# A change to a kernel

A Trainium2 kernel in Tile. Each change is traced through the code before it is run; then its result is given, and at the end why.

## The inputs

From the reference program:

~~~python
D_MODEL = 1024
BATCH = 1
SEQ = 512
DEPTH = 2
CHUNK = 64
Q_BLOCK = 128
EPS = 1e-6
MLA_HEADS = 6
MLA_Q_RANK = 256
MLA_KV_RANK = 128
MLA_NOPE = 64
MLA_ROPE = 32
MLA_V = 64
ROPE_THETA = 10000.0
DIFF_HEADS = 6
DIFF_QK = 32
DIFF_V = 2 * DIFF_QK
CH_HEADS = 4
CH_HD = 64
CH_LEFT = 8
CH_BAND = (CH_LEFT + 1) * CHUNK
REL_MAX = 256
N_REL = REL_MAX + CHUNK
MLA_WIDTH = MLA_HEADS * MLA_V
DIFF_WIDTH = DIFF_HEADS * DIFF_V
CH_WIDTH = CH_HEADS * CH_HD
MIX_WIDTH = MLA_WIDTH + DIFF_WIDTH + CH_WIDTH
IN_MLA = MLA_Q_RANK + MLA_KV_RANK + MLA_ROPE
IN_DIFF = 2 * DIFF_HEADS * 2 * DIFF_QK + DIFF_HEADS * DIFF_V
IN_CH = 3 * CH_WIDTH
IN_WIDTH = IN_MLA + IN_DIFF + IN_CH
D_FF = 2816
CONV_W = 3
DEPTH_2 = 1
N_HEADS_ATTN = 8
HEAD_DIM = 64
D_ATTN = N_HEADS_ATTN * HEAD_DIM
D_SSM = D_MODEL // 2
SSM_GROUP = 16
N_SSM_GROUPS = D_SSM // SSM_GROUP
SSM_STATE = 64
DT_MIN = 1e-3
DT_MAX = 1e-1
N_EXPERT_GROUPS = 4
EXPERTS_PER_GROUP = 8
TOP_K = 2
D_EXPERT = D_MODEL // 4
def setup_inputs(seed=0):
    out = dict(first_inputs(seed))
    for name, value in second_inputs(seed + 1).items():
        if name != "x":
            out[name + "_2"] = value
    return out
def setup_inputs(seed=0):
    import zlib
    import numpy as np
    out = dict(_drawn_inputs(seed))
    spreads = {}
    factors = {'mla_q_norm': 3.001,
     'mla_kv_norm': 2.957,
     'diff_norm': 3.172,
     'mla_out_norm': 2.887,
     'chunk_out_norm': 4.49,
     'norm_mix_g_2': 2.827,
     'q_norm_g_2': 7.855,
     'k_norm_g_2': 5.667,
     'ssm_A_re_2': 64.0,
     'ssm_B_im_2': 2.765,
     'ssm_C_re_2': 2.673,
     'b_router_group_2': 29.057,
     'b_router_expert_2': 8.0,
     'ssm_C_im_2': 2.835,
     'norm_ffn_g_2': 3.905}
    for name, (base, spread) in spreads.items():
        noise = np.random.default_rng([zlib.crc32(name.encode()), seed]).standard_normal(out[name].shape)
        drawn = base * np.exp(spread * noise) if base else spread * noise
        out[name] = __import__('jax').numpy.asarray(drawn.astype(out[name].dtype))
    for name, factor in factors.items():
        out[name] = (out[name] * factor).astype(out[name].dtype)
    return out
~~~

## The kernel

This version passes the check below. Parts that the changes do not touch are left out, as marked.

~~~python
import math
from contextlib import ExitStack
import numpy as np
import concourse.bass as bass
import concourse.tile as tile
from concourse import mybir
F32 = mybir.dt.float32
F32R = mybir.dt.float32r
BF16 = mybir.dt.bfloat16
I32 = mybir.dt.int32
AF = mybir.ActivationFunctionType
OP = mybir.AluOpType
AX = mybir.AxisListType
PSUM = bass.MemoryType.PSUM
DRAM = bass.MemoryType.DRAM
S = 512
D = 1024
KD = 8
EPS = 1e-6
NEG = -1e30
LAYERS = 2
DFF = 2816
KF = DFF // 128
QOFF = [0, 128, 384, 768]
QW = 1280
ROPE_INV = [
# ... lines 27 to 32 left out
_C = {}
_o = 0
for _n, _w in (("ident", 128), ("ones", 128), ("mchunk", 128), ("mcausal", 128), ("half", 2),
               ("inv", 1), ("sgn", 1), (None, 0),
               ("hsgn", 1), ("hneg", 1), ("iota", 64), ("npow", 16), ("dmask", 128)):
    if _n is None:
        NCST = _o
# ... lines 40 to 42 left out
NALL = _o
NSLOT = 512
NHB = 20
def _constants():
    c = np.zeros((128, NALL), np.float32)
    i = np.arange(128)
    def put(name, a):
        o, w = _C[name]
        c[:, o:o + w] = a
    put("ident", np.eye(128))
    put("ones", 1.0)
    put("mchunk", np.where((i[None, :] // 64) <= (i[:, None] // 64), 0.0, NEG))
    put("mcausal", np.where(i[None, :] <= i[:, None], 0.0, NEG))
    put("half", np.stack([i < 64, i >= 64], 1))
    inv = np.zeros((128, 1))
    sgn = np.ones((128, 1))
    for r in range(64):
        inv[64 + r, 0] = ROPE_INV[r % 16]
        if 32 <= r < 48:
            sgn[64 + r, 0] = -1.0
    put("inv", inv)
    put("sgn", sgn)
    put("hsgn", np.where(i < 64, 1.0, -1.0)[:, None])
    put("hneg", np.where(i < 64, -1.0, 1.0)[:, None])
    put("iota", np.arange(64)[None, :])
    put("npow", np.concatenate([np.arange(7, -1, -1), np.arange(1, 9)])[None, :])
    put("dmask", (i[:, None] >= 112) & ((i[None, :] % 16) == i[:, None] - 112))
    return c
_M = {}
# ... lines 72 to 75 left out
NMC = _o
def _moe_constants():
    c = np.zeros((128, NMC), np.float32)
    i = np.arange(128)
    def put(name, a):
        o, w = _M[name]
        c[:, o:o + w] = a
    put("ltri", i[:, None] < i[None, :])
    put("i4", np.arange(4))
    put("i8", np.arange(8))
    put("i32", np.arange(32))
    put("thr", np.repeat(np.arange(1, 4), 32) * 128.0 + 0.5)
    put("te", np.tile(np.arange(32), 3))
    put("tj", np.repeat(np.arange(1, 4), 32))
    put("pn", i[:, None] + 1)
    rows = np.zeros((128, 4, 2, 4), np.int32)
    t = 128 * np.arange(4)[None, :] + i[:, None]
# ... lines 93 to 97 left out
def _mtiles(w, cols):
    k = w.shape[0] // 128
    n = len(cols) // 128
    a = w[:, np.asarray(cols)]
    return np.ascontiguousarray(a.reshape(k, 128, n, 128).transpose(2, 1, 0, 3)).reshape(n, 128, k * 128)
def _cols(v):
    return np.ascontiguousarray(v.reshape(-1, 128).T)
SP1 = {"attn": 0, "mq": 8, "mkv": 10, "diff": 11, "mout": 14, "cout": 17, "ffn": 19, "cw": 27, "cb": 27 + 132}
NSP1 = 27 + 132 + 44
SP2 = {"fin": 0, "mix": 8, "ffn": 16, "qg": 24, "kg": 25, "bf": 26}
NSP2 = 27
def _host(inp):
    f = {k: np.asarray(v) for k, v in inp.items()}
    a = {"cst": _constants()}
    a["xT"] = np.ascontiguousarray(f["x"][0].T).reshape(KD, 128, S)
    a["pos"] = f["positions"].astype(np.int32).reshape(1, S)
    r = np.arange
    wp, wu, wo1, wo2, wfi, wfo, sp, tb = [], [], [], [], [], [], [], []
# ... lines 116 to 167 left out
    a["sp2"] = np.concatenate([
        _cols(f["final_norm"]), _cols(f["norm_mix_g_2"][0]), _cols(f["norm_ffn_g_2"][0]),
        np.tile(f["q_norm_g_2"][0], 2)[:, None], np.tile(f["k_norm_g_2"][0], 2)[:, None], bf], 1)
    def two(x, y):
        return np.concatenate([x, y], 0)
    ar, ai = f["ssm_A_re_2"][0].T, f["ssm_A_im_2"][0].T
    br, bi = (f[n][0].transpose(1, 0, 2).reshape(64, 512) for n in ("ssm_B_re_2", "ssm_B_im_2"))
    cr, ci = (f[n][0].transpose(2, 0, 1).reshape(64, 512) for n in ("ssm_C_re_2", "ssm_C_im_2"))
    a["ssa"] = np.concatenate([two(ar, ar), two(ai, ai)], 1)
    a["ssb"] = np.stack([two(br, bi), two(bi, br), two(cr, ci), two(ci, cr)])
    a["mcst"], a["mrow"] = _moe_constants()
    wr = np.concatenate([f["w_router_group_2"][0], f["w_router_expert_2"][0], np.zeros((D, 92), np.float32)], 1)
    a["wr"] = _mtiles(wr, r(128))
    a["br"] = np.concatenate([f["b_router_group_2"][0], f["b_router_expert_2"][0]]).reshape(1, 36)
    a["gffn"] = f["norm_ffn_g_2"].reshape(1, D)
    gu = np.concatenate([f["w_expert_gate_2"][0], f["w_expert_up_2"][0]], 2).reshape(32, 2, 4, 128, 512)
    dn = f["w_expert_down_2"][0].reshape(32, 1, 2, 128, 1024)
    a["we"] = np.concatenate([gu.transpose(0, 1, 3, 2, 4).reshape(32, 2, 128, 2048),
                              dn.transpose(0, 1, 3, 2, 4).reshape(32, 1, 128, 2048)], 1)
    a["ssdt"] = f["ssm_log_dt_2"].reshape(1, 32)
    a["ssd"] = f["ssm_D_2"].reshape(1, 512)
    return a
BUFS = {"xs": 4, "sqa": 1, "PT": 8, "xh": 4, "xl": 4, "ud": 4, "fd": 1, "xrd": 1, "tab": 1, "yb": 1, "ld": 1, "Bd": 1, "hld": 10, "vd": 5}
class K:
    def __init__(self, tc, A, out, stop=None, dbg=None):
        self.tc, self.nc, self.A, self.out = tc, tc.nc, A, out
        self.stop, self.dbg = stop, dbg
        self.n = 0
    def T(self, pool, shape, dt, tag):
        self.n += 1
        return pool.tile(shape, dt, tag=tag, name=f"{tag}_{self.n}", bufs=BUFS.get(tag))
    def run(self):
        nc, tc = self.nc, self.tc
        with ExitStack() as c:
            e = c.enter_context
            self.cp = e(tc.tile_pool(name="cp", bufs=1))
            self.dr = e(tc.tile_pool(name="dr", bufs=2, space=DRAM))
            self.pacc = e(tc.tile_pool(name="pacc", bufs=3, space=PSUM))
            self.ps = e(tc.tile_pool(name="ps", bufs=2, space=PSUM))
            self.pt = e(tc.tile_pool(name="pt", bufs=2, space=PSUM))
            self.po = e(tc.tile_pool(name="po", bufs=1, space=PSUM))
            self.smp = e(tc.tile_pool(name="smp", bufs=6))
            self.late = ExitStack()
            with ExitStack() as c2:
                e = c2.enter_context
                self.wfp = e(tc.tile_pool(name="wfp", bufs=3))
                self.wsp = e(tc.tile_pool(name="wsp", bufs=2))
                self.xp = e(tc.tile_pool(name="xp", bufs=2))
                self.rp = e(tc.tile_pool(name="rp", bufs=1))
                self.hb = e(tc.tile_pool(name="hb", bufs=NHB))
                self.spp = e(tc.tile_pool(name="spp", bufs=2))
                self.vp = e(tc.tile_pool(name="vp", bufs=1))
# ... lines 220 to 225 left out
    def psum(self, pool, tag, shape=(128, 512)):
        return self.T(pool, list(shape), F32, tag)
    def split(self, hi, lo, src, scale=None):
        nc = self.nc
        if scale is None:
            nc.scalar.activation(hi, src, AF.Copy)
            nc.vector.tensor_tensor(lo, src, hi.bitcast(F32), op=OP.subtract)
        else:
            nc.scalar.activation(hi, src, AF.Copy, scale=scale)
            nc.vector.scalar_tensor_tensor(lo, src, scale, hi.bitcast(F32), op0=OP.mult, op1=OP.subtract)
    def mm3(self, out, lh, rh, start, stop):
        mm = self.nc.tensor.matmul
        mm(out, lh[0], rh[0], start=start, stop=False)
        mm(out, lh[0], rh[1], start=False, stop=False)
        self.last_mm = mm(out, lh[1], rh[0], start=False, stop=stop).ins
    def weights(self, src):
        nc = self.nc
        n = src.shape[-1]
        w = self.T(self.wfp, [128, 1024], F32, "w")[:, :n]
        nc.sync.dma_start(w, src)
        hi = self.T(self.wsp, [128, 1024], F32R, "wh")[:, :n]
        lo = self.T(self.wsp, [128, 1024], F32R, "wl")[:, :n]
        self.split(hi, lo, w)
        return hi, lo
    def proj(self, w, o, h, acc, first=True, last=True):
        n = len(h)
        for k in range(n):
            c = slice(o + 128 * k, o + 128 * k + 128)
            self.mm3(acc, (w[0][:, c], w[1][:, c]), h[k], first and k == 0, last and k == n - 1)
    def newton(self, v, n):
# ... lines 256 to 266 left out
        return y
    def tok_sums(self, sqs, rhs, n):
        pt = self.psum(self.pt, "t")
        for t in range(4):
            for i, sq in enumerate(sqs):
                self.nc.tensor.matmul(pt[:, n * t:n * t + n], sq[:, 128 * t:128 * t + 128], rhs,
                                      start=i == 0, stop=i == len(sqs) - 1)
        return pt[:, :4 * n]
    def rstd(self, sqs, width, scale=None):
        nc = self.nc
        pt = self.tok_sums(sqs, self.c("ones")[:, 0:1], 1)
        v = self.T(self.smp, [128, 8], F32, "nv")[:, :4]
        nc.vector.tensor_scalar(v, pt, 1.0 / width, EPS, op0=OP.mult, op1=OP.add)
        y = self.newton(v, 4)
        if scale is not None:
            y2 = self.T(self.smp, [128, 8], F32, "ny")[:, :4]
            nc.vector.tensor_scalar(y2, y, scale, None, op0=OP.mult)
            y = y2
        return y
    def bcast(self, y):
        pt = self.psum(self.pt, "t")
        for t in range(4):
            self.nc.tensor.matmul(pt[:, 128 * t:128 * t + 128], y[:, t:t + 1].to_broadcast([128, 128]),
                                  self.c("ident"), start=True, stop=True)
        return pt
    def bcast_sb(self, y, tag="R"):
        pt = self.bcast(y)
        r = self.T(self.rp, [128, 512], F32, tag)
        self.nc.scalar.copy(r, pt)
        return r
    def c(self, name):
        o, w = _C[name]
        if o >= NCST:
            return self.cst2[:, o - NCST:o - NCST + w]
        return self.cst[:, o:o + w]
    def setup(self):
        nc, A, cp = self.nc, self.A, self.cp
        self.cst = self.T(cp, [128, NCST], F32, "cst")
        self.sp = self.T(self.spp, [128, NSP1], F32, "sp")
# ... lines 306 to 314 left out
        self.CS = self.T(cp, [128, 512], F32, "CS")
        self.Bd = self.T(self.dr, [6, 128, QW], F32, "Bd")
    def tables(self):
        nc, A, cp = self.nc, self.A, self.cp
        with self.tc.tile_pool(name="st", bufs=1) as st:
            pi = self.T(st, [128, 512], I32, "pi")
            nc.gpsimd.dma_start(pi, A["pos"].to_broadcast([128, 512]))
            pf = self.T(st, [128, 512], F32, "pf")
            nc.vector.tensor_copy(pf, pi)
            qi = self.T(st, [128, 4], I32, "qi")
            nc.gpsimd.dma_start(qi, A["pos"].rearrange("a (t p) -> p (a t)", p=128))
            posq = self.T(st, [128, 4], F32, "posq")
            nc.vector.tensor_copy(posq, qi)
            nc.vector.tensor_scalar(posq, posq, -1.0, None, op0=OP.mult)
            R = slice(64, 128)
            ang = self.T(st, [128, 512], F32, "ang")
            nc.vector.tensor_scalar(ang[R], pf[R], self.c("inv")[R], None, op0=OP.mult)
            kk = self.T(st, [128, 512], F32, "kk")
            nc.vector.tensor_scalar(kk[R], ang[R], 1.0 / (2 * math.pi), 12582912.0, op0=OP.mult, op1=OP.add)
            nc.vector.tensor_scalar(kk[R], kk[R], 12582912.0, None, op0=OP.subtract)
            self.reduce_2pi(ang[R], kk[R])
            q = slice(64, 96)
            nc.scalar.activation(ang[q], ang[q], AF.Abs)
            nc.vector.tensor_scalar(ang[q], ang[q], -1.0, math.pi / 2, op0=OP.mult, op1=OP.add)
            nc.vector.tensor_scalar(ang[R], ang[R], math.pi, -math.pi, op0=OP.min, op1=OP.max)
            nc.scalar.activation(self.CS[R], ang[R], AF.Sin, scale=self.c("sgn")[R])
            dist = self.T(st, [128, QW], F32, "dist")
            for t in range(4):
                n = 128 * (t + 1)
                nc.scalar.activation(dist[:, QOFF[t]:QOFF[t] + n], pf[:, :n], AF.Abs, bias=posq[:, t:t + 1])
            for h in range(6):
                B = self.T(st, [128, QW], F32, f"B{h % 2}")
                nc.vector.tensor_scalar(B, dist, -(2.0 ** (-8.0 * (h + 1) / 6)) * 32.0 ** 0.5, None, op0=OP.mult)
                nc.gpsimd.dma_start(self.Bd[h], B)
            z = self.T(st, [128, 256], F32, "z")
            nc.gpsimd.memset(z, 0.0)
            self.vt = []
            self.vi = 0
            for i in range(2):
                t = []
                for a in "hl":
                    v = self.T(self.vp, [128, 4, 192], F32R, f"v{a}{i}")
                    nc.vector.tensor_copy(v[:, :, 64:128], z.rearrange("p (a b) -> p a b", a=4))
                    t.append(v)
                self.vt.append(t)
    def reduce_2pi(self, x, k):
        nc = self.nc
        rest = 2 * math.pi
        for bits in (2, 9, 17, None):
            if bits is None:
                p = float(np.float32(rest))
            else:
                p = math.floor(rest * 2.0 ** bits) / 2.0 ** bits
                rest -= p
            nc.vector.scalar_tensor_tensor(x, k, -p, x, op0=OP.mult, op1=OP.add)
    def x_in(self):
        nc, A = self.nc, self.A
        self.xd = [A["xT"][m] for m in range(KD)]
        self.hn = []
        for m in range(KD):
            x = self.T(self.xp, [128, 512], F32, "xs")
            nc.sync.dma_start(x, self.xd[m])
            self.h_tile(x, m, self.sp[:, SP1["attn"] + m:SP1["attn"] + m + 1])
    def h_tile(self, x, m, gain):
        nc = self.nc
        if m == 0:
            self.sqacc = self.T(self.xp, [128, 512], F32, "sqa")
            nc.scalar.activation(self.sqacc, x, AF.Square)
        else:
            sq = self.T(self.xp, [128, 512], F32, "sq")
            nc.scalar.activation(sq, x, AF.Square)
            nc.vector.tensor_tensor(self.sqacc, self.sqacc, sq, op=OP.add)
        hi = self.T(self.hb, [128, 512], F32R, "hb")
        lo = self.T(self.hb, [128, 512], F32R, "hb")
        self.split(hi, lo, x, scale=gain)
        self.hn.append((hi, lo))
    def x_new(self, x, m, gain, xd):
        self.nc.sync.dma_start(xd, x)
        self.h_tile(x, m, gain)
    def xdram(self):
        d = self.T(self.dr, [KD, 128, 512], F32, "xd")
        return [d[m] for m in range(KD)]
    def pv(self, E, vt, hd, o):
        nc = self.nc
        groups = [[(0, 0)], [(1, 0), (3, 384)], [(2, 0)]]
        PT = {}
        for g in groups:
            bank = self.psum(self.pt, "t")
            w = 0
            for kt, off in g:
                for qt in range(kt, 4):
                    c = off + 128 * (qt - kt)
                    nc.tensor.transpose(bank[:, c:c + 128], E[:, QOFF[qt] + 128 * kt:QOFF[qt] + 128 * kt + 128], self.c("ident"))
                    w = max(w, c + 128)
            hi = self.T(self.ap, [128, 512], F32R, "PT")
            lo = self.T(self.ap, [128, 512], F32R, "PT")
            self.split(hi[:, :w], lo[:, :w], bank[:, :w])
            for kt, off in g:
                n = 512 - 128 * kt
                PT[kt] = (hi[:, off:off + n], lo[:, off:off + n])
        vh, vl = vt
        s = slice(64 * hd, 64 * hd + 128)
        for i, kt in enumerate((0, 1, 3, 2)):
            self.mm3(o[:, 128 * kt:512], (vh[:, kt, s], vl[:, kt, s]), PT[kt],
                     hd == 0 and i == 0, hd == 1 and i == 3)
    def vtile(self, src, parts):
        nc = self.nc
        i = self.vi
        self.vi = (i + 1) % len(self.vt)
        hi, lo = self.vt[i]
        bank = self.psum(self.pt, "t")
        bv = bank.rearrange("p (k b c) -> p k b c", k=4, b=2)
        ident = self.c("ident")
        for b, (a, p) in enumerate(zip(src, parts)):
            for k in range(4):
                n = p.stop - p.start
                if n == 128:
                    nc.tensor.transpose(bank[:, 128 * k:128 * k + 128], a[:, 128 * k:128 * k + 128], ident)
                else:
                    nc.tensor.transpose(bv[:, k, b, :], a[p, 128 * k:128 * k + 128], ident[p, p])
        dh = hi.rearrange("p k (b c) -> p k b c", b=3)[:, :, 0:3:2, :]
        dl = lo.rearrange("p k (b c) -> p k b c", b=3)[:, :, 0:3:2, :]
        self.split(dh, dl, bv)
        return hi, lo
    def softmax(self, score, bias=None, scale=1.0, mask=None):
        nc = self.nc
        E = self.T(self.ap, [128, QW], F32, "E")
        sm = self.T(self.smp, [128, 4], F32, "sm")
        for qt in range(4):
            n = 128 * (qt + 1)
            sp = self.psum(self.ps, "s")
            score(qt, sp[:, :n])
            nc.tensor.matmul(sp[:, n - 128:n], self.identb, mask, start=False, stop=True)
            e = E[:, QOFF[qt]:QOFF[qt] + n]
            mx = self.T(self.smp, [128, 1], F32, "mx")
            if bias is None:
                nc.vector.reduce_max(mx, sp[:, :n], axis=AX.X, negate=True)
                nc.scalar.activation(e, sp[:, :n], AF.Exp, bias=mx, accum_out=sm[:, qt:qt + 1])
            else:
                nc.vector.tensor_tensor_reduce(out=e, in0=sp[:, :n], in1=bias(qt, n), scale=-scale, scalar=3.0e38,
                                               op0=OP.add, op1=OP.min, accum_out=mx)
                nc.scalar.activation(e, e, AF.Exp, bias=mx, scale=-1.0, accum_out=sm[:, qt:qt + 1])
        r = self.T(self.smp, [128, 4], F32, "rs")
        nc.vector.reciprocal(r, sm)
        return E, r
    def normalise(self, E, r, eng):
        nc = self.nc
        for qt in range(4):
            e = E[:, QOFF[qt]:QOFF[qt] + 128 * (qt + 1)]
            if eng == "v":
                nc.vector.tensor_scalar(e, e, r[:, qt:qt + 1], None, op0=OP.mult)
            else:
                nc.scalar.activation(e, e, AF.Copy, scale=r[:, qt:qt + 1])
    def layer(self, l):
        tc = self.tc
        if l == 0:
            self.tables()
        with ExitStack() as c:
            e = c.enter_context
            self.ap = e(tc.tile_pool(name=f"ap{l}", bufs=6))
            self.qkp = e(tc.tile_pool(name=f"qk{l}", bufs=18))
            self.tfp = e(tc.tile_pool(name=f"tf{l}", bufs=6))
            self.attention(l)
        with ExitStack() as c:
            e = c.enter_context
            self.hp = e(tc.tile_pool(name=f"hid{l}", bufs=40))
            self.fp = e(tc.tile_pool(name=f"ffn{l}", bufs=3))
            self.ffn(l)
    def attention(self, l):
        nc, tc, A, sp = self.nc, self.tc, self.A, self.sp
        h = self.hn
        wsrc = A["wp"][l]
        HB = lambda dt=F32R: self.T(self.hb, [128, 512], dt, "hb")
        TF = lambda dt=F32: self.T(self.tfp, [128, 512], dt, "tf")
        QK = lambda: self.T(self.qkp, [128, 512], F32R, "qk")
        y = self.rstd([self.sqacc], D)
        R = self.bcast_sb(y)
        lamt = TF()[:, :128]
        nc.gpsimd.dma_start(lamt, A["lam"][l].to_broadcast([128, 128]))
        lv = lamt.rearrange("p (a b c) -> p a b c", a=2, b=2)
        lp = self.T(self.smp, [128, 2, 32], F32, "lp")
        nc.vector.tensor_tensor(lp, lv[:, :, 0, :], lv[:, :, 1, :], op=OP.mult)
        ls = self.T(self.smp, [128, 2], F32, "ls")
        nc.vector.reduce_sum(ls, lp, axis=AX.X)
        le = self.T(self.smp, [128, 2], F32, "le")
        nc.scalar.activation(le, ls, AF.Exp)
        lam = self.T(self.smp, [128, 1], F32, "lam")
        lam_init = 0.8 - 0.6 * math.exp(-0.3 * l)
        nc.vector.tensor_tensor(lam, le[:, 0:1], le[:, 1:2], op=OP.subtract)
        nc.vector.tensor_scalar(lam, lam, lam_init, None, op0=OP.add)
        def gain(name, i):
            return sp[:, SP1[name] + i:SP1[name] + i + 1]
        def mtile(i):
            w = self.weights(wsrc[i])
            acc = self.psum(self.pacc, "acc")
            self.proj(w, 0, h, acc)
            return acc
        def latent(ids, name, width, scale=None):
            hl, sqs = [], []
            for j, i in enumerate(ids):
                acc = mtile(i)
                raw = TF()
                nc.vector.tensor_tensor(raw, acc, R, op=OP.mult)
                sq = self.T(self.xp, [128, 512], F32, "sq")
                nc.scalar.activation(sq, raw, AF.Square)
                sqs.append(sq)
                a, b = QK(), QK()
                self.split(a, b, raw, scale=gain(name, j))
                hl.append((a, b))
            return hl, self.rstd(sqs, width, scale)
        cq, rq = latent((0, 1), "mq", 256, 96.0 ** -0.5)
        ckv, rkv = latent((2,), "mkv", 128)
        pt = self.bcast(rq)
        RQ = self.T(self.rp, [128, 512], F32, "RQ")
        nc.scalar.copy(RQ[0:64], pt[0:64])
        nc.vector.tensor_tensor(RQ[64:128], pt[64:128], self.CS[64:128], op=OP.mult)
        Rkv = self.bcast_sb(rkv, "Rkv")
        acc = mtile(3)
        kt = TF()
        U = slice(64, 128)
        nc.vector.tensor_tensor(kt[U], acc[U], R[U], op=OP.mult)
        nc.vector.tensor_tensor(kt[U], kt[U], self.CS[U], op=OP.mult)
        kr = TF()
        nc.vector.tensor_tensor(kr[64:96], kt[64:96], kt[96:128], op=OP.add)
        nc.vector.tensor_copy(kr[96:128], kr[64:96])
        krh, krl = QK(), QK()
        self.split(krh[U], krl[U], kr[U])
        o_tiles = []
        for p in range(3):
            w = self.weights(A["wu"][l, p])
            qs, ks, vs = [], [], []
            for hd in range(2):
                acc = self.psum(self.pacc, "acc")
                self.proj(w, 256 * hd, cq, acc)
                t = TF()
                nc.vector.tensor_tensor(t, acc, RQ, op=OP.mult)
                q = (QK(), QK())
                self.split(q[0], q[1], t)
                qs.append(q)
                acc = self.psum(self.pacc, "acc")
                self.proj(w, 512 + 128 * hd, ckv, acc)
                t = TF()
                nc.vector.tensor_tensor(t, acc, Rkv, op=OP.mult)
                k = (QK(), QK())
                self.split(k[0][0:64], k[1][0:64], t[0:64])
                for i, s in enumerate((krh, krl)):
                    nc.sync.dma_start(k[i][U].bitcast(F32), s[U].bitcast(F32))
                ks.append(k)
                vs.append(t)
            vt = self.vtile(vs, (U, U))
            o = self.psum(self.po, "o")
            for hd in range(2):
                def score(qt, out, q=qs[hd], k=ks[hd]):
                    c = slice(128 * qt, 128 * qt + 128)
                    n = 128 * (qt + 1)
                    nc.tensor.matmul(out, q[0][:, c], k[0][:, :n], start=True, stop=False)
                    nc.tensor.matmul(out, q[0][:, c], k[1][:, :n], start=False, stop=False)
                    nc.tensor.matmul(out, q[1][:, c], k[0][:, :n], start=False, stop=False)
                E, r = self.softmax(score, mask=self.mchunk)
                self.normalise(E, r, "s")
                self.pv(E, vt, hd, o)
            ot = HB(F32)
            nc.vector.tensor_copy(ot, o)
            o_tiles.append(ot)
        def norm_out(tiles, name, width):
            sqs = []
            for i, t in enumerate(tiles):
                sq = self.T(self.xp, [128, 512], F32, "sq")
                nc.scalar.activation(sq, t, AF.Square)
                if i == 0:
                    sqs = sq
                else:
                    nc.vector.tensor_tensor(sqs, sqs, sq, op=OP.add)
            rr = self.bcast_sb(self.rstd([sqs], width), "Ro")
            res = []
            for i, t in enumerate(tiles):
                nc.vector.scalar_tensor_tensor(t, t, gain(name, i), rr, op0=OP.mult, op1=OP.mult)
                a, b = HB(), HB()
                self.split(a, b, t)
                res.append((a, b))
            return res
        o_all = norm_out(o_tiles, "mout", 384)
        def spill(i):
            acc = mtile(i)
            t = TF()
            nc.vector.tensor_tensor(t, acc, R, op=OP.mult)
            hl = TF(F32R), TF(F32R)
            self.split(hl[0], hl[1], t)
            d = self.T(self.dr, [2, 128, 512], F32, "hld")
            for j in range(2):
                nc.sync.dma_start(d[j], hl[j].bitcast(F32))
            return d
        def spill_v(i):
            acc = mtile(i)
            t = TF()
            nc.vector.tensor_tensor(t, acc, R, op=OP.mult)
            d = self.T(self.dr, [128, 512], F32, "vd")
            nc.sync.dma_start(d, t)
            return d
        def values(d):
            vf = TF()
            nc.sync.dma_start(vf, d)
            return self.vtile([vf], [slice(0, 128)])
        chunk = [(spill(13 + 3 * p), spill(14 + 3 * p), spill_v(15 + 3 * p)) for p in range(2)]
        diff = [(spill(4 + 3 * p), spill(5 + 3 * p), spill_v(6 + 3 * p)) for p in range(3)]
        o_tiles = []
        for p in range(2):
            dq, dk, dv = chunk[p]
            vt = values(dv)
            o = self.psum(self.po, "o")
            for hd in range(2):
                rows = slice(64 * hd, 64 * hd + 64)
                q, k0, k1 = QK(), QK(), QK()
                for g in range(2):
                    gr = slice(64 * g, 64 * g + 64)
                    nc.sync.dma_start(q[gr].bitcast(F32), dq[g, rows, :])
                    nc.sync.dma_start(k0[gr].bitcast(F32), dk[0, rows, :])
                    nc.sync.dma_start(k1[gr].bitcast(F32), dk[1, rows, :])
                TB = TF()
                nc.sync.dma_start(TB, A["tb"][l, 2 * p + hd])
                nc.scalar.activation(TB, TB, AF.Copy, scale=8.0)
                def score(qt, out, q=q, k0=k0, k1=k1):
                    c = slice(128 * qt, 128 * qt + 128)
                    n = 128 * (qt + 1)
                    nc.tensor.matmul(out, q[:, c], k0[:, :n], start=True, stop=False)
                    nc.tensor.matmul(out, q[:, c], k1[:, :n], start=False, stop=False)
                E, r = self.softmax(score, bias=lambda qt, n: TB[:, 384 - 128 * qt:512], scale=0.125, mask=self.mchunk)
                self.normalise(E, r, "s")
                self.pv(E, vt, hd, o)
            ot = HB(F32)
            nc.vector.tensor_copy(ot, o)
            o_tiles.append(ot)
        o_all += norm_out(o_tiles, "cout", 256)
        scale_d = 32.0 ** -0.5
        for p in range(3):
            stacks = []
            for s in range(2):
                d = diff[p][s]
                tiles = []
                for i in range(4):
                    t = QK()
                    for g in range(4):
                        part = g // 2 if s == 0 else g % 2
                        nc.sync.dma_start(t[32 * g:32 * g + 32].bitcast(F32), d[part, 32 * i:32 * i + 32, :])
                    tiles.append(t)
                stacks.append(tiles)
            vt = values(diff[p][2])
            o = self.psum(self.po, "o")
            for hd in range(2):
                B = self.T(self.ap, [128, QW], F32, "E")
                nc.sync.dma_start(B, self.Bd[2 * p + hd])
                es = []
                for m in range(2):
                    def score(qt, out, q=stacks[0][2 * hd + m], k=stacks[1][2 * hd + m]):
                        nc.tensor.matmul(out, q[:, 128 * qt:128 * qt + 128], k[:, :128 * (qt + 1)], start=True, stop=False)
                    es.append(self.softmax(score, bias=lambda qt, n: B[:, QOFF[qt]:QOFF[qt] + n], scale=scale_d, mask=self.mchunk))
                (E0, r0), (E1, r1) = es
                rl = self.T(self.smp, [128, 4], F32, "rs")
                nc.vector.tensor_scalar(rl, r1, lam, None, op0=OP.mult)
                self.normalise(E1, rl, "s")
                for qt in range(4):
                    c = slice(QOFF[qt], QOFF[qt] + 128 * (qt + 1))
                    nc.vector.scalar_tensor_tensor(E0[:, c], E0[:, c], r0[:, qt:qt + 1], E1[:, c], op0=OP.mult, op1=OP.subtract)
                self.pv(E0, vt, hd, o)
            ot = TF()
            nc.vector.tensor_copy(ot, o)
            sq = self.T(self.xp, [128, 512], F32, "sq")
            nc.scalar.activation(sq, ot, AF.Square)
            pt = self.tok_sums([sq], self.c("half"), 2)
            v = self.T(self.smp, [128, 8], F32, "nv")
            nc.vector.tensor_scalar(v, pt, 1.0 / 64, EPS, op0=OP.mult, op1=OP.add)
            yy = self.newton(v, 8)
            rep = self.T(self.tfp, [128, 8, 64], F32, "tf")
            nc.scalar.activation(rep, yy.unsqueeze(2).to_broadcast([128, 8, 64]), AF.Copy, scale=1.0 - lam_init)
            pt = self.psum(self.pt, "t")
            rf = rep.rearrange("p a b -> p (a b)")
            for t in range(4):
                nc.tensor.matmul(pt[:, 128 * t:128 * t + 128], rf[:, 128 * t:128 * t + 128], self.c("ident"), start=True, stop=True)
            nc.vector.scalar_tensor_tensor(ot, ot, gain("diff", p), pt, op0=OP.mult, op1=OP.mult)
            a, b = HB(), HB()
            self.split(a, b, ot)
            o_all.append((a, b))
        xold = self.xd
        self.xd = self.xdram()
        for m in range(KD):
            w = self.weights(A["wo1"][l, m])
            acc = self.psum(self.pacc, "acc")
            self.proj(w, 0, o_all[:7], acc)
            xo = self.T(self.xp, [128, 512], F32, "xs")
            nc.sync.dma_start(xo, xold[m])
            nc.vector.tensor_tensor(xo, acc, xo, op=OP.add)
            nc.sync.dma_start(self.xd[m], xo)
        self.hn = []
        w = self.weights(A["wo2"][l])
        for m in range(KD):
            acc = self.psum(self.pacc, "acc")
            self.proj(w, 128 * m, o_all[7:], acc)
            xo = self.T(self.xp, [128, 512], F32, "xs")
            nc.sync.dma_start(xo, self.xd[m])
            nc.vector.tensor_tensor(xo, acc, xo, op=OP.add)
            self.x_new(xo, m, gain("ffn", m), self.xd[m])
    def ffn(self, l):
        nc, A, sp = self.nc, self.A, self.sp
        h = self.hn
        R = self.bcast_sb(self.rstd([self.sqacc], D))
# ... lines 720 to 734 left out
        for i in range(KF):
# ... lines 736 to 738 left out
            nc.vector.tensor_tensor(u, u, g, op=OP.mult)
            pool, tag = (self.hp, "hid") if i < 20 else (self.hb, "hb")
            hi = self.T(pool, [128, 512], F32R, tag)
            lo = self.T(pool, [128, 512], F32R, tag)
            self.split(hi, lo, u)
            hid.append((hi, lo))
        last = l == LAYERS - 1
        self.sp = self.T(self.spp, [128, NSP1], F32, "sp")
        if not last:
            nc.sync.dma_start(self.sp, A["sp"][l + 1])
        else:
            self.sp = self.sp[:, :NSP2 + 8]
            nc.sync.dma_start(self.sp[:, :NSP2], A["sp2"])
# ... lines 752 to 754 left out
        self.xd = self.xdram()
        for m in range(KD):
            acc = self.psum(self.pacc, "acc")
            for k0, k1 in ((0, 8), (8, 16), (16, 22)):
                w = self.weights(A["wfo"][l, m][:, 128 * k0:128 * k1])
                self.proj(w, 0, hid[k0:k1], acc, first=k0 == 0, last=k1 == KF)
            xo = self.T(self.xp, [128, 512], F32, "xs")
            nc.sync.dma_start(xo, xold[m])
            xn = xo
            nc.vector.tensor_tensor(xn, acc, xo, op=OP.add)
            if not last:
                self.x_new(xn, m, self.sp[:, SP1["attn"] + m:SP1["attn"] + m + 1], self.xd[m])
            else:
                self.last_x(xn, m)
    def last_x(self, xn, m):
        nc = self.nc
        sp = self.sp
        gf = sp[:, SP2["fin"] + m:SP2["fin"] + m + 1]
        if m == 0:
            self.sqacc2 = self.T(self.rp, [128, 512], F32, "Ro")
            nc.scalar.activation(self.sqacc2, xn, AF.Square, scale=gf)
        else:
            sq = self.T(self.xp, [128, 512], F32, "sq")
            nc.scalar.activation(sq, xn, AF.Square, scale=gf)
            nc.vector.tensor_tensor(self.sqacc2, self.sqacc2, sq, op=OP.add)
        self.x_new(xn, m, sp[:, NSP2 + m:NSP2 + m + 1], self.xd[m])
    def mixer(self):
        nc, tc, A = self.nc, self.tc, self.A
        sp = self.sp
        y1 = self.rstd([self.sqacc], D)
        pt = self.tok_sums([self.sqacc2], self.c("ones")[:, 0:1], 1)
        yy = self.T(self.smp, [128, 8], F32, "na")[:, :4]
# ... lines 787 to 792 left out
        nc.vector.tensor_tensor(y12, y1, y2, op=OP.mult)
        self.R1 = self.bcast_sb(y1, "RQ")
        R = self.bcast_sb(y12)
        h = self.hn
        def mtile(i):
            w = self.weights(A["wz"][i])
            acc = self.psum(self.pacc, "acc")
            self.proj(w, 0, h, acc)
            return acc
        def small(w, k, hh):
            acc = self.psum(self.pacc, "acc")
            self.proj(w, 0, hh, acc)
            return acc
        gs = []
        outer = ExitStack()
        self.gsp = outer.enter_context(tc.tile_pool(name="gsp", bufs=8))
        with ExitStack() as c:
            e = c.enter_context
            self.sq_ = e(tc.tile_pool(name="ssm", bufs=1))
            self.sy = e(tc.tile_pool(name="ssy", bufs=8))
            yg = self.ssm(mtile, R)
            for m in range(KD):
                acc = mtile(5 + m)
                t = self.T(self.gsp, [128, 512], F32, "gs")
# ... lines 817 to 820 left out
            for m in range(4):
# ... lines 822 to 826 left out
                hl = self.T(self.sq_, [128, 2, 512], F32R, ("ET", "big", "G1", "G2")[m])
                self.split(hl[:, 0], hl[:, 1], t)
                ys.append((hl[:, 0], hl[:, 1]))
            for m in range(KD):
                w = self.weights(A["wps"][m])
                acc = small(w, 4, ys)
                nc.vector.tensor_tensor(gs[m], acc, gs[m], op=OP.mult)
        with ExitStack() as c:
            e = c.enter_context
            self.yap = e(tc.tile_pool(name="yap", bufs=8))
            with ExitStack() as c2:
                e2 = c2.enter_context
                self.ap = e2(tc.tile_pool(name="ap2", bufs=2))
                self.qkp = e2(tc.tile_pool(name="qk2", bufs=10))
                self.tfp = e2(tc.tile_pool(name="tf2", bufs=4))
                ya = self.forget(mtile, R)
            mp = e(tc.tile_pool(name="mixp", bufs=16))
            gp = e(tc.tile_pool(name="gp", bufs=3))
            mixed = []
            pv = self.last_mm
            for m in range(KD):
                with tc.issue_after(pv):
                    acc = mtile(25 + m)
# ... lines 850 to 856 left out
                a, b = (self.T(mp, [128, 512], F32R, "mix") for _ in range(2))
                self.split(a, b, g)
                mixed.append((a, b))
            mrp = self.late.enter_context(tc.tile_pool(name="mrp", bufs=1, side="right"))
# ... lines 861 to 898 left out
    def ssm(self, mtile, R):
        nc, A, P = self.nc, self.A, self.sq_
        TT = nc.vector.tensor_tensor
        Q = lambda tag, shape=(128, 512): self.T(P, list(shape), F32, tag)
# ... lines 903 to 912 left out
        are, aim = sa[:, 0:32], sa[:, 32:64]
        ard, al = Q("ard", (128, 32)), Q("al", (128, 32))
        TT(ard, are, dt, op=OP.mult)
        TT(al, aim, dt, op=OP.mult)
        k = Q("k32", (128, 32))
        def turns(x):
            nc.vector.tensor_scalar(k, x, 1.0 / (2 * math.pi), 12582912.0, op0=OP.mult, op1=OP.add)
            nc.vector.tensor_scalar(k, k, 12582912.0, None, op0=OP.subtract)
            self.reduce_2pi(x, k)
        def halves(x, name):
            hi = self.T(P, [128, 32], F32R, name + "h")
            lo = Q(name + "l", (128, 32))
            nc.scalar.activation(hi, x, AF.Copy)
            TT(lo, x, hi.bitcast(F32), op=OP.subtract)
            return hi.bitcast(F32), lo
# ... lines 928 to 945 left out
        TT(den, are, are, op=OP.mult)
# ... lines 947 to 952 left out
        TT(q1, br, are, op=OP.mult)
# ... lines 954 to 956 left out
        TT(q2, bi, are, op=OP.mult)
# ... lines 958 to 974 left out
        for i in range(4):
            gq = slice(8 * i, 8 * i + 8)
            U = Q("U", (128, 8, 64))
# ... lines 978 to 990 left out
            def W4(x):
                return x.unsqueeze(3).to_broadcast([128, 8, 8, 16])
            def C4(x):
                return x.unsqueeze(2).to_broadcast([128, 8, 8, 16])
# ... lines 995 to 1008 left out
            E = Q("Eg", (128, 8, 192))
# ... lines 1010 to 1019 left out
            M = Q("M", (128, 128))
            TT(M, dm[:, 128 * i:128 * i + 128], self.c("dmask"), op=OP.mult)
            TT(M, bank[:, :128], M, op=OP.add)
            KT = Q("KT", (128, 8, 128))
# ... lines 1024 to 1026 left out
            J = lambda x: x[:, gq].unsqueeze(2).to_broadcast([128, 8, 64])
# ... lines 1028 to 1031 left out
            CT, SS = self.sin_cos(P, an, kk, lo, None, self.c("hsgn"))
# ... lines 1033 to 1044 left out
            Z = Q("lo", (128, 8, 64))
# ... lines 1046 to 1050 left out
            Y = Q("ET", (64, 8, 8, 16))
# ... lines 1052 to 1070 left out
    def forget_gate(self, acc, R):
# ... lines 1072 to 1074 left out
        nc.vector.tensor_tensor(f, acc[r], R[r], op=OP.mult)
# ... lines 1076 to 1081 left out
        F = self.T(P, [8, 512], F32, "lo")
        nc.vector.tensor_tensor_scan(F, g, f, 0.0, op0=OP.mult, op1=OP.add)
        nc.vector.tensor_scalar(F, F, -8.0, None, op0=OP.mult)
        self.fd = self.T(self.dr, [8, 512], F32, "fd")
        nc.sync.dma_start(self.fd, F)
    def forget(self, mtile, R):
        nc, sp = self.nc, self.sp
        TF = lambda: self.T(self.tfp, [128, 512], F32, "tf")
        QK = lambda: self.T(self.qkp, [128, 512], F32R, "qk")
        res = []
        for p in range(4):
# ... lines 1093 to 1121 left out
            for hd in range(2):
# ... lines 1123 to 1129 left out
                B = TF()
                nc.sync.dma_start(B, self.fd[2 * p + hd:2 * p + hd + 1, :].to_broadcast([128, 512]))
                def score(qt, out, q=q, k0=k0, k1=k1):
                    c = slice(128 * qt, 128 * qt + 128)
                    n = 128 * (qt + 1)
                    nc.tensor.matmul(out, q[:, c], k0[:, :n], start=True, stop=False)
                    nc.tensor.matmul(out, q[:, c], k1[:, :n], start=False, stop=False)
# ... lines 1137 to 1145 left out
    def mc(self, name):
        o, w = _M[name]
        return self.mcst[:, o:o + w]
    def moe(self):
        nc, tc, A = self.nc, self.tc, self.A
        with ExitStack() as c:
            e = c.enter_context
            P = e(tc.tile_pool(name="moe", bufs=1))
            self.rt = e(tc.tile_pool(name="rt", bufs=1))
            self.mw = e(tc.tile_pool(name="mw", bufs=3))
            self.mx = e(tc.tile_pool(name="mx", bufs=2))
# ... lines 1157 to 1183 left out
    def dynamic(self, ev, jv):
        nc = self.nc
        we = self.A["we"][bass.ds(ev, 1)].rearrange("a c p f -> (a c) p f")
        sl = self.T(self.mx, [128, 4], I32, "sl")
        src = self.tab.rearrange("(j r) e w -> j r e w", r=128)[bass.ds(jv, 1), :, bass.ds(ev, 1), :]
        nc.sync.dma_start(sl, src.rearrange("a r b w -> (a r) (b w)"))
        return we, sl
# ... lines 1191 to 1203 left out
    def route(self, M):
        nc, tc, A, P = self.nc, self.tc, self.A, self.rt
        TT = nc.vector.tensor_tensor
# ... lines 1207 to 1222 left out
        L = self.T(P, [128, 4, 36], F32, "L")
# ... lines 1224 to 1226 left out
        def exps(x, n, tag):
            mx = self.T(P, [128, 4, 1], F32, tag + "m")
            nc.vector.tensor_reduce(mx, x, axis=AX.X, op=OP.max)
            d = self.T(P, [128, 4, n], F32, tag)
            TT(d, x, mx.to_broadcast([128, 4, n]), op=OP.subtract)
            nc.scalar.activation(d, d, AF.Exp)
            return d
# ... lines 1234 to 1254 left out
        OH = []
# ... lines 1256 to 1285 left out
        tab = self.tab.rearrange("r e w -> (r e) w")
# ... lines 1287 to 1291 left out
        self.slots = self.T(M, [128, 32, 4], I32, "slots")
# ... lines 1293 to 1297 left out
        on = self.T(P, [128, 96], F32, "on")
        nc.vector.memset(on, 1.0)
        inc = self.T(P, [128, 96], F32, "inc")
        nc.vector.tensor_tensor_scan(inc, on, fl, 0.0, op0=OP.mult, op1=OP.add)
# ... lines 1302 to 1313 left out
        ld = self.T(self.dr, [2, 8], I32, "ld")
# ... lines 1315 to 1320 left out
    def nodep(self, i, key):
        self.tc.declare_no_dep(i.ins, group=key, reason="rows of different slots")
        self.tc.add_to_no_dep_group(key, i.ins)
    def expert(self, i, we, sl):
        nc = self.nc
        ident = self.c("ident")
        IO = bass.IndirectOffsetOnAxis
        W = []
# ... lines 1329 to 1348 left out
        acc = self.psum(self.pacc, "acc")
# ... lines 1350 to 1374 left out
def kernel(**inputs):
# ... lines 1376 to 1379 left out
    for name, a in _host(inputs).items():
        a = np.ascontiguousarray(a)
        arrays[f"in_{name}"] = a
        aps[name] = nc.dram_tensor(f"in_{name}", a.shape, mybir.dt.from_np(a.dtype), kind="ExternalInput").ap()
    out = nc.dram_tensor("out_0", (S, D), F32, kind="ExternalOutput").ap()
# ... lines 1385 to 1389 left out
~~~

## The check

Each version is built for the chip and then run in the instruction-level simulator with its race detector on. The run must end, and the outputs must be finite and agree with the reference within bounds. A version can fail by a data race, a semaphore race, a deadlock, NaN or inf, wrong values, a read of memory that it has not written, or a refusal by the build. The simulator fills memory that was never written with NaN and refuses most reads of bytes that still belong to an earlier tile. Tile gives a tile its slot at its first write; tiles of one tag take their slots in the order in which the code first writes them, while other ready work may be reordered; a deadlock over slots is found when the kernel is built.

## Change 1, to the kernel above

~~~diff
--- before.py
+++ after.py
@@ -616,7 +616,6 @@
             nc.sync.dma_start(vf, d)
             return self.vtile([vf], [slice(0, 128)])
         chunk = [(spill(13 + 3 * p), spill(14 + 3 * p), spill_v(15 + 3 * p)) for p in range(2)]
-        diff = [(spill(4 + 3 * p), spill(5 + 3 * p), spill_v(6 + 3 * p)) for p in range(3)]
         o_tiles = []
         for p in range(2):
             dq, dk, dv = chunk[p]
@@ -639,7 +638,7 @@
                     nc.tensor.matmul(out, q[:, c], k0[:, :n], start=True, stop=False)
                     nc.tensor.matmul(out, q[:, c], k1[:, :n], start=False, stop=False)
                 E, r = self.softmax(score, bias=lambda qt, n: TB[:, 384 - 128 * qt:512], scale=0.125, mask=self.mchunk)
-                self.normalise(E, r, "s")
+                self.normalise(E, r, "v")
                 self.pv(E, vt, hd, o)
             ot = HB(F32)
             nc.vector.tensor_copy(ot, o)
@@ -647,9 +646,10 @@
         o_all += norm_out(o_tiles, "cout", 256)
         scale_d = 32.0 ** -0.5
         for p in range(3):
+            diff = (spill(4 + 3 * p), spill(5 + 3 * p), spill_v(6 + 3 * p))
             stacks = []
             for s in range(2):
-                d = diff[p][s]
+                d = diff[s]
                 tiles = []
                 for i in range(4):
                     t = QK()
@@ -658,7 +658,7 @@
                         nc.sync.dma_start(t[32 * g:32 * g + 32].bitcast(F32), d[part, 32 * i:32 * i + 32, :])
                     tiles.append(t)
                 stacks.append(tiles)
-            vt = values(diff[p][2])
+            vt = values(diff[2])
             o = self.psum(self.po, "o")
             for hd in range(2):
                 B = self.T(self.ap, [128, QW], F32, "E")
~~~

### Trace

1. Hunks in order.
 - Hunk 1 deletes the list `diff`: nine `mtile` calls before the chunk heads (tags `w`, `wh`, `wl`, `acc`, `tf`, DRAM `hld` and `vd`).
 - Hunk 2 makes the chunk heads' `normalise` use `nc.vector.tensor_scalar` in place, on `E`.
 - Hunk 3 puts three spills at the top of each diff trip and reads `diff[s]`.
 - Hunk 4 reads `diff[2]` for the values.

2. Hunk 2, operands. `e` is fp32 SBUF, up to 512 wide, and `r[:, qt:qt + 1]` is a [128,1] fp32 scalar. The Trainium skill's VectorE page allows such a pointer scalar. The result is the same product, exact alias in and out, and `r` is written by `reciprocal` before. Tile orders the new engine pair. This closes.

3. Hunks 3 and 4, indices. Trip 0 spills tiles 4, 5, 6; trip 1 spills 7, 8, 9; trip 2 spills 10, 11, 12. These match the old `diff[p]`. `d[part, ...]` reads two rows of `hld`, both written by the `for j` loop. DRAM tiles: 4 chunk and 6 diff `hld` tiles, and 2 + 3 `vd`. The data is right.

4. Which lifetimes grew? `mtile` runs `self.proj(w, 0, h, acc)`, and `h` is `self.hn`: 8 pairs, 16 tiles of tag `hb`. `BUFS` has no `hb`, so the pool's `NHB = 20` holds. Formerly the last reader of `h` was mtile(12), before any chunk head. Now it is mtile(12) in diff trip 2, after both chunk trips and two diff trips.

5. Count `hb` in layer 0. `h` holds 16. The three MLA trips each do `ot = HB(F32)`: 19. `norm_out(o_tiles, "mout", 384)` then takes `a, b = HB(), HB()`: a0 takes the 20th slot. b0 finds none: `ot0` is still read by the very subtraction that writes b0, `ot1` and `ot2` have their own splits to come, a0 is read at `wo1`, and all 16 of `h` have later readers. So b0 waits for a tile of `h`.

6. Did that stall the earlier version too? Yes, but b0 then waited only for the spills 13 to 18 and 4 to 12, which need `w`, `wh`, `wl`, `acc` and `tf` slots, none of which depends on b0. They could be scheduled ahead as ready work, and `h` came free. That explains how 20 slots sufficed.

7. Can the remaining spills still run ahead now? Chunk trip 0: `pv` writes `o` (pool `po`, bufs=1), and its reader is `nc.vector.tensor_copy(ot, o)` with `ot = HB(F32)`. This `ot` is first written after b0 in the tag's order, and has no slot anyway. So the single `o` is never released, and the `o` of chunk trip 1 is never written, nor that of diff trip 0.

8. Diff trip 0's spills: earlier `tf` tiles are `vf` and `TB`, whose readers need not have `o`, so mtile(4..6) might get through. Its own later `ot = TF()` is written by a copy from diff trip 0's `o`, which does not exist. First writes of `tf` keep code order, so `t = TF()` in spill(7) of trip 1 cannot get its slot.

9. Does `h` need that write? Its release needs only the matmuls of mtile(7) to mtile(12), six `acc` tiles. `pacc` has bufs=3, and the reader of the first is `nc.vector.tensor_tensor(t, acc, R, op=OP.mult)` into the blocked `t`. At most three of the six can be written, so the fourth, mtile(10), stops. All of `h` is read by every `mtile`, so no tile of `h` is freed.

10. The cycle: b0 and chunk `ot` need an `hb` slot; that needs mtile(10..12); those need `acc` slots; those need spill(7)'s `tf`; that follows diff trip 0's `ot`; that needs `o`; that needs chunk trip 0's `ot` copied. Would another scheduling order break it? Each edge is a data dependency, a slot count or the first-write order of one tag, so no priority choice removes one.

11. Remaining places: `self.vt` has two pairs in rotation with the same vtile order, and no pool or tile size changed, so no space question arises. The left-out lines do not enter this chain.

12. Weighing: values, indices and the VectorE multiply hold. The extended life of the 16 `hb` tiles closes a slot cycle certain on every schedule, met in layer 0 while the kernel is being built. The forecast is a deadlock.

Verdict before the run: it deadlocks (chance of passing: 3 in 100).

### Result

The version deadlocked.

~~~text
DeadlockException: Deadlock detected!
Tile sp_2546_11240 (needed by I-11241, InstDMACopy from kernel.py::751) is waiting for a slot of tag 'sp' of pool 'spp' (bufs=2); all of that tag's slots are held by sp_1245_5353, sp_2_97.
Tile xs_867_3284 (needed by I-3285, InstDMACopy from kernel.py::704) is waiting for a slot of tag 'xs' of pool 'xp' (bufs=4); all of that tag's slots are held by xs_847_3156, xs_852_3188, xs_857_3220, xs_862_3252.
Tile hb_330_1229 (needed by I-1231, InstTensorTensor from kernel.py::232) is waiting for a slot of tag 'hb' of pool 'hb' (bufs=20); all of that tag's slots are held by hb_10_113, hb_13_121, hb_14_122, hb_17_130, hb_18_131, hb_190_738, hb_21_139, hb_22_140, hb_252_962, hb_25_148, hb_26_149, hb_29_157, hb_30_158, hb_314_1186, hb_329_1228, hb_33_166, hb_34_167, hb_5_103, hb_6_104, hb_9_112.
Tile o_433_1663 (needed by I-1737, InstMatmult from kernel.py::238) is waiting for a slot of tag 'o' of pool 'po' (bufs=1); all of that tag's slots are held by o_381_1481.
Tile PT_477_1811 (needed by I-1813, InstActivation from kernel.py::231) is waiting for a slot of tag 'PT' of pool 'ap0' (bufs=8); all of that tag's slots are held by PT_450_1717, PT_451_1718, PT_453_1726, PT_454_1727, PT_456_1733, PT_457_1734, PT_474_1802, PT_475_1803.
Tile acc_731_2718 (needed by I-2719, InstMatmult from kernel.py::238) is waiting for a slot of tag 'acc' of pool 'pacc' (bufs=3); all of that tag's slots are held by acc_617_2303, acc_625_2343, acc_633_2383.
Tile wh_745_2794 (needed by I-2796, InstActivation from kernel.py::231) is waiting for a slot of tag 'wh' of pool 'wsp' (bufs=2); all of that tag's slots are held by wh_729_2714, wh_737_2754.
Tile w_853_3192 (needed by I-3193, InstDMACopy from kernel.py::245) is waiting for a slot of tag 'w' of pool 'wfp' (bufs=3); all of that tag's slots are held by w_744_2792, w_843_3128, w_848_3160.
If the tiles on a line above must be live at the same time, raise bufs= for their tag or give some of them another tag.
[cut]
~~~

## Trying a fix

Steps 5 to 10 found it. hb_330 is b0, o_381 chunk trip 0's accumulator, acc_617, acc_625 and acc_633 mtile(7) to mtile(9), acc_731 mtile(10). The spills need temporaries outside tf's order; xs, unused between x_in and wo1, supplies them without more space.

~~~diff
--- before.py
+++ after.py
@@ -487,4 +487,5 @@
         HB = lambda dt=F32R: self.T(self.hb, [128, 512], dt, "hb")
         TF = lambda dt=F32: self.T(self.tfp, [128, 512], dt, "tf")
+        XS = lambda dt=F32: self.T(self.xp, [128, 512], dt, "xs")
         QK = lambda: self.T(self.qkp, [128, 512], F32R, "qk")
         y = self.rstd([self.sqacc], D)
@@ -597,7 +598,7 @@
         def spill(i):
             acc = mtile(i)
-            t = TF()
+            t = XS()
             nc.vector.tensor_tensor(t, acc, R, op=OP.mult)
-            hl = TF(F32R), TF(F32R)
+            hl = XS(F32R), XS(F32R)
             self.split(hl[0], hl[1], t)
             d = self.T(self.dr, [2, 128, 512], F32, "hld")
@@ -607,5 +608,5 @@
         def spill_v(i):
             acc = mtile(i)
-            t = TF()
+            t = XS()
             nc.vector.tensor_tensor(t, acc, R, op=OP.mult)
             d = self.T(self.dr, [128, 512], F32, "vd")
~~~

All nine late spills can now run ahead of b0: their xs, w, wh, wl and acc predecessors need no new hb slot. The last one frees the 16 tiles of h. A spill holds three xs tiles against four slots, each freed by its split or DMA; wo1's xs tiles come later. No pool grows. The remaining risk is another order between tags, judged small. Chance of passing: 88 in 100.

The patched version passed the check.

The run confirms the cause and `tf` as the link, and the patch cures the fault for the check; no chip ran it. The change's code stays, but the late spills' products must still read a tile of `h` for the last time before `hb_330` can be written, and `wo1`'s `xs` loads now follow them in first-write order. "unused between x_in and wo1" holds for layer 0; in layer 1 the earlier use is `ffn`. Moving the chunk spills to `xs` was not tested alone.

## Why change 1 failed

By the check's text a slot is given at the first write, in code order within a tag, while other ready work may run ahead. Before the change the late spills had no blocked tile before them in any tag, so they ran ahead and freed `self.hn`. Placed in the diff trips, those of trips 1 and 2 stood in tag `tf` behind diff trip 0's `ot`, which needed that same release.

On a chip. The build stops while the instructions are being ordered, so no program exists and nothing reaches a chip.

The trace in hindsight. The forecast was right. Steps 5 and 7 to 10 decided it: 16 + 3 + 1 = 20 `hb` tiles, and late spills that cannot run ahead to free them. The message confirms the 20 holders, the single `o` and the stop at the fourth product. As shown, it has no `tf` line; the patched version, which moved the spills' temporaries from `tf` to `xs` and left `NHB` at 20, bears step 8's link out. No deciding step rested on left-out lines.

To carry over. When a projection is moved later past loops that take tiles from the same tag as its inputs, count that tag's slots with the inputs still live. If they do not suffice, the late projection must be able to run ahead: in each of its own tags (here `acc`, `tf`, `w`, `wh`, `wl` among them) no earlier first write, and no release of a slot that it needs, may wait for the same release.
